# A change to a kernel

A Trainium2 kernel in raw Bass. Each change is traced through the code before it is run; then its result is given, and at the end why.

## The inputs

From the reference program:

~~~python
D_MODEL = 1024
BATCH = 1
SEQ = 256
DEPTH = 2
N_MIXERS = 2
N_ATTN_LAYERS = (DEPTH + 1) // 2
N_HGRN_LAYERS = DEPTH // 2
DILATED_GROUPS = ((128, 1), (512, 4), (2048, 16))
N_GROUPS = len(DILATED_GROUPS)
ATTN_HEADS = 8
ATTN_HEAD_DIM = D_MODEL // ATTN_HEADS
ATTN_WIDTH = ATTN_HEADS * ATTN_HEAD_DIM
NUM_BUCKETS = 32
MAX_DISTANCE = 2048
HGRN_HEADS = 8
HGRN_KDIM = 128
HGRN_VDIM = D_MODEL // HGRN_HEADS
HGRN_FWD = HGRN_HEADS * HGRN_KDIM
HGRN_CHUNK = 64
FFN_HIDDEN = ((8 * D_MODEL // 3 + 255) // 256) * 256
RMS_EPS = 1e-6
kernel_name = "hybrid_dilated_attn_hgrn2_swiglu_adaln"
_drawn_inputs = setup_inputs
def setup_inputs(seed: int = 0) -> dict:
    key = jax.random.key(seed)
    ks = jax.random.split(key, 20)
    f32 = jnp.float32
    def nrm(k, shape, fan_in, mult=1.0):
        return jax.random.normal(k, shape, f32) * (mult * fan_in ** -0.5)
    def gain(k, shape):
        return 1.0 + 0.05 * jax.random.normal(k, shape, f32)
    return {
        "x": jax.random.normal(ks[0], (BATCH, SEQ, D_MODEL), f32),
        "c": jax.random.normal(ks[1], (BATCH, D_MODEL), f32),
        "rel_bias": 0.5 * jax.random.normal(ks[2], (NUM_BUCKETS, N_GROUPS * ATTN_HEADS), f32),
        "ada_w": nrm(ks[3], (DEPTH, D_MODEL, 6 * D_MODEL), D_MODEL, 0.5),
        "ada_b": 0.02 * jax.random.normal(ks[4], (DEPTH, 6 * D_MODEL), f32),
        "norm_mix": gain(ks[5], (DEPTH, D_MODEL)),
        "norm_ffn": gain(ks[6], (DEPTH, D_MODEL)),
        "attn_w_qkv": nrm(ks[7], (N_ATTN_LAYERS, D_MODEL, N_GROUPS * 3 * ATTN_WIDTH), D_MODEL),
        "attn_w_out": nrm(ks[8], (N_ATTN_LAYERS, ATTN_WIDTH, D_MODEL), ATTN_WIDTH),
        "attn_q_gain": gain(ks[9], (N_ATTN_LAYERS, N_GROUPS, ATTN_HEAD_DIM)),
        "attn_k_gain": gain(ks[10], (N_ATTN_LAYERS, N_GROUPS, ATTN_HEAD_DIM)),
        "hgrn_w_in": nrm(ks[11], (N_HGRN_LAYERS, D_MODEL, 2 * HGRN_FWD + 2 * D_MODEL), D_MODEL),
        "hgrn_w_out": nrm(ks[12], (N_HGRN_LAYERS, D_MODEL, D_MODEL), D_MODEL),
        "hgrn_gnorm": gain(ks[13], (N_HGRN_LAYERS, HGRN_VDIM)),
        "hgrn_lower_bounds": jax.random.normal(ks[14], (DEPTH, HGRN_FWD), f32),
        "ffn_w1": nrm(ks[15], (DEPTH, D_MODEL, FFN_HIDDEN), D_MODEL),
        "ffn_w3": nrm(ks[16], (DEPTH, D_MODEL, FFN_HIDDEN), D_MODEL),
        "ffn_w2": nrm(ks[17], (DEPTH, FFN_HIDDEN, D_MODEL), FFN_HIDDEN),
    }
def setup_inputs(seed=0):
    import zlib
    import numpy as np
    out = dict(_drawn_inputs(seed))
    spreads = {}
    factors = {'norm_mix': 4.039,
     'attn_q_gain': 8.0,
     'attn_k_gain': 8.0,
     'hgrn_gnorm': 5.375,
     'hgrn_lower_bounds': 3.429,
     'norm_ffn': 3.932}
    for name, (base, spread) in spreads.items():
        noise = np.random.default_rng([zlib.crc32(name.encode()), seed]).standard_normal(out[name].shape)
        drawn = base * np.exp(spread * noise) if base else spread * noise
        out[name] = __import__('jax').numpy.asarray(drawn.astype(out[name].dtype))
    for name, factor in factors.items():
        out[name] = (out[name] * factor).astype(out[name].dtype)
    return out
~~~

## The kernel

This version passes the check below. Parts that the changes do not touch are left out, as marked.

~~~python
from contextlib import ExitStack
import numpy as np
import concourse.bass as bass
from concourse import mybir
ALU = mybir.AluOpType
ACT = mybir.ActivationFunctionType
AX_X = mybir.AxisListType.X
F32 = mybir.dt.float32
F32R = mybir.dt.float32r
I32 = mybir.dt.int32
P = 128
SEQ = 256
D = 1024
KC = D // P
# ... lines 15 to 17 left out
NG = len(GROUPS)
# ... lines 19 to 22 left out
NF = F // FC
EPS = 1e-6
MASKED = -1e30
UNIT = 2048
RAW = 6
# ... lines 28 to 32 left out
ADA_COLS = D
FIRST = 8
# ... lines 35 to 46 left out
UNITS = M_FFN1 + 3 * NF
# ... lines 48 to 74 left out
def hybrid_trunk(nc, a, out):
    TABLE = 2 * P + P - 1
    GH = NG * HEADS
    with ExitStack() as ctx:
# ... lines 79 to 82 left out
        bank = [ctx.enter_context(nc.psum_tensor(f"bank{i}", [P, 512], F32)) for i in range(8)]
        ring_at = -(-nc.sbuf_base // 32) * 32
        ring = sb("ring", [P, RAW * UNIT])
        raw = nc.alloc_sbuf_tensor_at("raw", [P, RAW, UNIT], F32, offset=ring_at)
        wlo = nc.alloc_sbuf_tensor_at("wlo", [P, RAW, UNIT], F32R, offset=ring_at)
# ... lines 88 to 93 stand in the diff
        oT_hi = sb("oT_hi", [P, KC, SEQ], F32R)
        oT_lo = sb("oT_lo", [P, KC, SEQ], F32R)
        gate = sb("gate", [P, 2, D])
        ident = sb("ident", [P, P])
        ones = sb("ones", [P, P])
        rows = sb("rows", [80, P])
        cols = sb("cols", [P, 80])
        cact = sb("cact", [P, KC])
        mod_a = sb("mod_a", [P, 2, 2, KC])
# ... lines 103 to 105 left out
        small = sb("small", [P, 64])
# ... lines 107 to 118 left out
        hT = part(0, [KC, SEQ])
        xn = part(3072, [T, D])
        first_w = [part(at, [ADA_COLS]) for at in (2048, 5120, 6144, 7168, 8192, 11264, 12288, 13312)]
# ... lines 122 to 127 left out
        bias = part(12800, [2, NG, SEQ])
# ... lines 129 to 148 left out
        spare_hi = {M_FFN0 + 1: nc.alloc_sbuf_tensor_at("spare0", [P, UNIT], F32R, offset=arena_at + 4 * 9216),
                    M_IN + 1: nc.alloc_sbuf_tensor_at("spare1", [P, UNIT], F32R, offset=arena_at + 4 * 7168),
                    M_FFN1 + 1: nc.alloc_sbuf_tensor_at("spare2", [P, UNIT], F32R, offset=arena_at + 4 * 6144)}
        def split_of(m):
            second = [n for n in sorted(spare_hi) if n <= m]
            return ("split_second", len(second)) if m in spare_hi else ("split", m + 1 - len(second))
        def hi_of(m):
            return spare_hi[m][:, :] if m in spare_hi else whi[:, m % SPL, :]
        def first_shift(kc):
            c = (48 if kc >= 4 else 56) + kc % 4
            return small[:, c:c + 1]
# ... lines 160 to 162 left out
        raw_in = [sem(f"raw_in{i}") for i in range(RAW)]
        ada_in = [sem(f"ada_in{i}") for i in range(ADA_RING)]
        first_in = [sem(f"first_in{i}") for i in range(2 * FIRST)]
        bias_in = [sem(f"bias_in{i}") for i in range(2)]
        names = """x_in c_in rows_in masks_in rel_in tab_out out_done half_in
# ... lines 168 to 175 stand in the diff
            att_s att_m att_nm att_p att_rs att_pn att_tr pt_ev att_pv ot_hi ot_ev
            f_sil f_hid f_tr f_hi f_lo
            yres_t y_first y_half newton
            r_nat r_tr r_tev r_fg r_k r_ln r_lk r_S r_G r_D r_E r_q r_mm r_A r_zero r_X r_o r_oev r_osq r_ored r_oln r_orstd
            r_on r_otr r_ohi r_olo""".split()
        s = {n: sem(n) for n in names}
        block = ctx.enter_context(nc.Block())
        def cols_of(w, c0, n, k0, nk):
            return w.rearrange("(k p) n -> p k n", p=P)[:, k0:k0 + nk, c0:c0 + n]
        def pieces(m):
            if m < M_OUT0:
                pr, j = divmod(m, QU)
                j = ORDER0[j] if pr == 0 else j
                w = a["attn_w_qkv"][0]
                col = lambda g, which: (3 * g + which) * D + pr * 256
                if j == 8:
                    return [(cols_of(w, col(2, 2), 256, 0, 8), 8, 0, 256)]
                k0 = 4 * (j % 2)
                left, right = ((j // 2, 0), (j // 2, 1)) if j < 6 else ((0, 2), (1, 2))
                return [(cols_of(w, col(*left), 256, k0, 4), 4, 0, 256), (cols_of(w, col(*right), 256, k0, 4), 4, 256, 256)]
            if M_IN <= m < M_OUT1:
                c, j = divmod(m - M_IN, 2)
                first = [1024, 0, 1536, 512, 2048, 2560, 3072, 3584][c]
                return [(cols_of(a["hgrn_w_in"][0], first, 512, 4 * j, 4), 4, 0, 512)]
            for base, w in ((M_OUT0, a["attn_w_out"][0]), (M_OUT1, a["hgrn_w_out"][0])):
                if base <= m < base + 4:
                    return [(cols_of(w, 0, 1024, 2 * (m - base), 2), 2, 0, 1024)]
            layer, r = (0, m - M_FFN0) if m < M_IN else (1, m - M_FFN1)
            kind, j = ffn_step(r)
            if kind == 2:
                return [(cols_of(a["ffn_w2"][layer], 0, 1024, 2 * j, 2), 2, 0, 1024)]
            return [(cols_of(a["ffn_w1"][layer], j * FC, FC, 4 * kind, 4), 4, 0, FC),
                    (cols_of(a["ffn_w3"][layer], j * FC, FC, 4 * kind, 4), 4, FC, FC)]
# ... lines 209 to 227 left out
        for m in range(UNITS):
            came[m % RAW] += 16 * len(pieces(m))
            need.append(came[m % RAW])
        def load_bias(sp, h):
            if h >= 2:
                sp.wait_ge(s["att_nm"], 2 * (h - 1))
            skewed = bass.AP(scratch.tensor, h * TABLE, [[1, P], [HEADS * TABLE, NG], [1, SEQ]])
            sp.dma_start(bias[:, h % 2], skewed).then_inc(bias_in[h % 2], 16)
        @block.sync
# ... lines 237 to 246 stand in the diff
                if m >= RAW:
                    sp.wait_ge(s["pe_unit"], m - RAW + 1)
# ... lines 249 to 273 stand in the diff
                load_unit(m)
                if m == RAW - 1:
                    sp.wait_ge(s["tab_cp"], 1)
# ... lines 277 to 283 stand in the diff
                for h in range(2, HEADS):
                    if m == QU * (h // 2 + 1) + 4 * (h % 2):
                        load_bias(sp, h)
            for b in range(2 * T):
                t, c = divmod(b, 2)
                sp.wait_ge(s["res"], 4 * 3 + b + 1)
                sp.dma_start(out[0, t * P:(t + 1) * P, c * 512:(c + 1) * 512], x[:, t, c * 512:(c + 1) * 512]
                             ).then_inc(s["out_done"], 16)
            sp.wait_ge(s["out_done"], 16 * 2 * T)
        @block.gpsimd
        def _(pool):
            pool.memset(ident[:], 0.0).then_inc(s["pool_setup"], 1)
            pool.memset(ones[:], 1.0).then_inc(s["pool_setup"], 1)
# ... lines 297 to 299 left out
            pool.affine_select(out=ident[:], in_=ident[:], compare_op=ALU.not_equal, fill=1.0, base=0,
                               pattern=[[-1, P]], channel_multiplier=1).then_inc(s["pool_setup"], 1)
            pool.memset(tiny[:], 1e-37).then_inc(s["pool_setup"], 1)
            for name, r0, nr in ROWS:
                src = a[name].rearrange(ROW_AP[name], d=P)
                pool.dma_start(rows[r0:r0 + nr, :], src).then_inc(s["rows_in"], 16)
            src = a["ada_b"][0:1, 0:2 * D].rearrange("a (k d) -> (a k) d", d=P)
            pool.dma_start(rows[BIAS0:BIAS0 + 2 * KC, :], src).then_inc(s["rows_in"], 16)
# ... lines 308 to 310 left out
                               a["rel_bias"][:, g * HEADS:(g + 1) * HEADS]).then_inc(s["rel_in"], 16)
            pool.dma_start(rel3[NG * BUCKETS:, :], a["mask_rows"]).then_inc(s["rel_in"], 16)
            pool.dma_start(tabw, a["distance_table"]).then_inc(s["rel_in"], 16)
            def ada_load(n):
                layer, b, k = n // (ADA_BLOCKS * KC), n // KC % ADA_BLOCKS, n % KC
# ... lines 316 to 322 stand in the diff
                    pool.wait_ge(s["ada_zero"], blk - 1)
# ... lines 324 to 330 stand in the diff
                               ).then_inc(ada_in[n % ADA_RING], 16)
            def split_second(m):
                pool.wait_ge(s["rounded"], m + 1)
                pool.tensor_tensor(wlo[:, m % RAW, :], raw[:, m % RAW, :], hi_of(m).bitcast(F32), ALU.subtract
# ... lines 335 to 388 left out
        LATE = 4 * (PAIRS - 1)
# ... lines 390 to 395 left out
        def probs(J):
            if J == LATE + 2:
                return part(6144, [768]), part(6912, [768])
            at = 384 if J == LATE + 1 else 0
# ... lines 400 to 413 left out
        def _(pe):
            def unit(m, lhs_hi, lhs_lo, nk, k0, n, dst, first, last, tiles=range(T), tile_done=None, ks=None,
                     cols=None, block_done=None, high=(), low=()):
                w = [v.rearrange("p (k n) -> p k n", k=nk) for v in (hi_of(m), wlo[:, m % RAW, :])]
                def product(lhs, w, t, start, stop):
                    for k in ks or range(nk):
                        for c in cols or range(len(dst[t])):
                            mm = nc.tensor.matmul(dst[t][c][:, 0:n], lhs[:, k0 + k, t * P:(t + 1) * P],
                                                  w[:, k, c * 512:c * 512 + n],
                                                  start=start and k == 0, stop=stop and k == nk - 1)
                    return mm
                pe.wait_ge(s["rounded"], m + 1)
                for name, value in high:
                    pe.wait_ge(s[name], value)
                for t in tiles:
# ... lines 429 to 436 left out
                    mm = product(lhs_lo, w[0], t, False, last)
                    if t == 0 and tile_done is not None:
                        mm.then_inc(s[tile_done], 1)
                if block_done is not None:
                    mm.then_inc(s[block_done], 1)
                if t == T - 1 and (ks is None or nk - 1 in ks) and cols is None:
                    mm.then_inc(s["pe_unit"], 1)
            def norm_t(q, t):
                if q and t:
                    pe.wait_ge(s["ada_ev"], pv[1])
                for g in range(2):
                    pe.wait_ge(s["xn_s"], 4 * q + 2 * t + g - 1 if q else t + 1)
                    for k in range(4):
                        c = (4 * g + k) * P
                        mm = nc.tensor.transpose(bank[4 + 2 * t + g][:, k * P:(k + 1) * P], xn[:, t, c:c + P], ident[:])
                    mm.then_inc(s["xn_tr"], 1)
            def first_units(q, m, dst):
                for t in range(T):
# ... lines 455 to 464 left out
                    unit(m + 2, hT_hi, hT_lo, 4, 0, 512, third, True, False, tiles=(0,), ks=(0, 1))
                    norm_t(q, 1)
                    unit(m + 2, hT_hi, hT_lo, 4, 0, 512, third, False, False, tiles=(0,), ks=(2, 3))
            pv = [0, 0]
            def reduce_task(r):
                blk, kind, half = TASKS[r]
                pe.wait_ge(s["ada_used"], KC * (blk - 1))
                if r:
                    pe.wait_ge(s["ada_ev"], r)
# ... lines 474 to 476 left out
                src = acc[:, blk % 2, :]
                if kind == "row":
                    mm = nc.tensor.matmul(bank[7][:], ones[:], src[:, half:half + 512], start=True, stop=True)
                else:
                    for j in range(kind):
# ... lines 482 to 517 stand in the diff
                w = [v.rearrange("p (k n) -> p k n", k=4) for v in (hi_of(m), wlo[:, m % RAW, :])]
                def product(lhs, w, t, start, stop, ks=range(4)):
                    for k in ks:
# ... lines 521 to 531 stand in the diff
                    pe.wait_ge(s["xn_hi"], 2 * half + 1)
                    product(hT_hi, w[0], 0, True, False)
                pe.wait_ge(s["xn_lo"], 2 * half + 1)
# ... lines 535 to 547 stand in the diff
            half_unit(1)
            pe.wait_ge(s["h0_raw"], 4)
            half_unit(2)
            def qkv_unit(m):
                if m < 6:
                    half_unit(m)
                    return
                pr, j = divmod(m, QU)
# ... lines 556 to 563 left out
                nk, w = (8, 256) if j == 8 else (4, 512)
                unit(m, hT_hi, hT_lo, nk, 0 if j == 8 else 4 * (j % 2), w, [[bank[b]], [bank[b + 1]]],
                     j % 2 == 0, j % 2 == 1 or j == 8)
            def qk_transposes(n, which):
# ... lines 568 to 572 left out
                elif which:
                    pe.wait_ge(s["mod_ev"], 2)
                for h in range(2):
                    for t in range(T):
                        c = t * 512 + (2 * which + h) * P
                        mm = nc.tensor.transpose(qk_bank(n, which)[:, h * SEQ + t * P:h * SEQ + (t + 1) * P],
                                                 qkn[:, n % 2, c:c + P], ident[:])
                mm.then_inc(s["qk_tr"], 1)
            def att_scores(J):
# ... lines 582 to 586 left out
                if J == LATE + 1:
                    pe.wait_ge(s["ot_ev"], LATE)
                    pe.wait_ge(s["ada_ev"], pv[1])
# ... lines 590 to 592 left out
                for g in range(NG):
                    dst = score_bank(J)[:, g * w:(g + 1) * w] if (g + 1) * w <= 512 else wide_bank(J)[:, 0:w]
                    base = hh * SEQ
                    mm = nc.tensor.matmul(dst, qT[:, pr % 2, g, base + qt * P:base + (qt + 1) * P],
                                          kT[:, pr % 2, g, base:base + w], start=True, stop=True)
                mm.then_inc(s["att_s"], 1)
            def att_transposes(J):
                qt = head_tile(J)[1]
                pe.wait_ge(s["att_pn"], J + 1)
                for i in range(len(blocks_of(qt))):
                    dst = score_bank(J) if i < 4 else wide_bank(J)
                    mm = nc.tensor.transpose(dst[:, i % 4 * P:(i % 4 + 1) * P], probs(J)[0][:, i * P:(i + 1) * P],
                                             ident[:])
                mm.then_inc(s["att_tr"], 1)
            def att_values(J):
# ... lines 608 to 613 left out
                if pv[1]:
                    pe.wait_ge(s["ada_ev"], pv[1])
                pv[0] = J + 1
                todo = blocks_of(qt)
                for i, (g, kt) in enumerate(todo):
                    c = g * 256 + hh * P
                    mm = nc.tensor.matmul(out_bank(J), vN[:, pr % 2, kt, c:c + P], probs(J)[1][:, i * P:(i + 1) * P],
                                          start=i == 0, stop=i == len(todo) - 1)
                mm.then_inc(s["att_pv"], 1)
# ... lines 623 to 773 left out
            def rec_values(half, t):
# ... lines 775 to 778 left out
                for h in range(4):
                    c = slice(h * P, (h + 1) * P)
                    v = slice(half * 512 + h * P, half * 512 + (h + 1) * P)
                    mm = nc.tensor.matmul(mixed_bank(half, t)[:, c], Am[:, t, c], rV[:, t, v], start=True, stop=t == 0)
                    if t:
                        mm = nc.tensor.matmul(mixed_bank(half, t)[:, c], Am[:, 2, c], rV[:, 0, v], start=False, stop=True)
                mm.then_inc(s["r_o"], 1)
            def rec_out_transposes(half, t):
                pe.wait_ge(s["r_on"], 2 * half + t + 1)
                for h in range(4):
                    mm = nc.tensor.transpose(mixed_bank(half, t)[:, h * P:(h + 1) * P],
                                             rV[:, t, (4 * half + h) * P:(4 * half + h + 1) * P], ident[:])
                mm.then_inc(s["r_otr"], 1)
# ... lines 792 to 832 left out
        def _(act):
            count = {}
            def copy(dst, src):
                return nc.scalar.activation(dst, src, ACT.Copy)
            def round_unit(m):
                if m >= UNITS:
                    return
                act.wait_ge(raw_in[m % RAW], need[m])
                if m >= SPL and m not in spare_hi:
                    act.wait_ge(s["pe_unit"], m - SPL + 1)
                copy(hi_of(m), raw[:, m % RAW, :]).then_inc(s["rounded"], 1)
            def ada_row(r):
                blk, _, half = TASKS[r]
                layer, what = divmod(blk, ADA_BLOCKS)
                act.wait_ge(s["ada_red"], r + 1)
                copy(gate[:, what // 5, half:half + 512], bank[7][:]).then_inc(s["ada_ev"], 1)
            def rsqrt(dst, src, ln_sem, out_sem, n, scale, bias=eps[:, 0:1]):
                nc.scalar.activation(dst, src, ACT.Ln, bias=bias, scale=scale).then_inc(s[ln_sem], 1)
                act.wait_ge(s[ln_sem], n + 1)
                nc.scalar.activation(dst, dst, ACT.Exp, scale=-0.5).then_inc(s[out_sem], 1)
            def norm_stats(q, t):
                if q:
                    n = 4 * q + 2 * t - 2
                    for c in range(2):
                        act.wait_ge(s["res"], 4 * (q - 1) + 2 * t + c + 1)
                        act.wait_ge(s["xn_ssq"], n + c)
                        nc.scalar.activation(part(2048, [512]), x[:, t, c * 512:(c + 1) * 512], ACT.Square,
                                             accum_out=small[:, t + 8 * c:t + 8 * c + 1]).then_inc(s["xn_ssq"], 1)
                        act.wait_ge(s["xn_ssq"], n + c + 1)
                        if c == 0:
                            nc.scalar.activation(small[:, 10 + t:11 + t], small[:, t:t + 1], ACT.Identity,
                                                 bias=eps[:, 0:1], scale=1.0 / D).then_inc(s["xn_b"], 1)
# ... lines 865 to 868 left out
                act.wait_ge(s["x_in"], 16)
# ... lines 870 to 872 left out
                nc.scalar.activation(sq[:, :, :].rearrange("p a b -> p (a b)"), x[:, t], ACT.Square,
                                     accum_out=small[:, t:t + 1]).then_inc(s["xn_ssq"], 1)
                act.wait_ge(s["xn_ssq"], t + 1)
                rsqrt(small[:, 2 + t:3 + t], small[:, t:t + 1], "xn_ln", "xn_rstd", t, 1.0 / D)
            def norm_round(q, t):
                layer, sub = q // 2, q % 2
                cut = slice(t * P, (t + 1) * P)
                act.wait_ge(s["xn_tr"], 4 * q + 2 * t + 2)
                for kc in range(4, KC):
                    if kc == 6:
                        act.wait_ge(s["xn_aff"], 2 * (q - 1) + t + 1)
                        copy(hT_hi[:, 0:4, cut], hT[:, 0:4, cut]).then_inc(s["xn_hi"], 1)
                    i = nc.scalar.activation(hT[:, kc, cut], bank[5 + 2 * t][:, (kc - 4) * P:(kc - 3) * P],
                                             ACT.Identity, bias=mod_b[:, layer, sub, kc:kc + 1],
                                             scale=mod_a[:, layer, sub, kc:kc + 1])
                i.then_inc(s["xn_aff_s"], 1)
                act.wait_ge(s["xn_aff_s"], 2 * (q - 1) + t + 1)
# ... lines 890 to 896 stand in the diff
            nc.scalar.preload_act_table_set("natural_log_exp_and_others")
            for t in range(T):
                norm_stats(0, t)
                if t == 0:
                    act.wait_ge(s["newton"], 3)
                    nc.scalar.activation(xn[:, 0], x[:, 0], ACT.Copy, scale=small[:, 2:3]).then_inc(s["xn_s"], 1)
            act.wait_ge(s["newton"], 6)
            nc.scalar.activation(xn[:, 1], x[:, 1], ACT.Copy, scale=small[:, 3:4]).then_inc(s["xn_s"], 1)
            for t in range(T):
                for g in range(2):
                    act.wait_ge(s["xn_tr"], 2 * t + g + 1)
                    copy(hT[:, 4 * g:4 * g + 4, t * P:(t + 1) * P],
# ... lines 909 to 925 stand in the diff
                    act.wait_ge(s["qk_red"], n)
                b = chunk_bank(5 * (n // 3) + n % 3)
                for t in range(T):
                    i = nc.scalar.activation(sq[:, t], bank[b + t][:], ACT.Square)
                i.then_inc(s["qk_sq"], 1)
            def qk_rsqrt(n):
# ... lines 932 to 934 left out
                rsqrt(small[:, 16:24], small[:, 8:16], "qk_ln", "qk_rstd", n, 1.0 / P)
            def qk_evac(n, which):
                pr, g = divmod(n, 3)
# ... lines 938 to 941 left out
                dst, src = view((qT, kT)[which][:, pr % 2, g, :]), view(qk_bank(n, which)[:])
                if which == 0:
                    src = src[:, :, ::-1]
                nc.scalar.activation(dst, src, ACT.Copy, scale=gains[:, which * NG + g:which * NG + g + 1]
                                     ).then_inc(s["qk_tev"], 1)
            def v_evac(pr, c):
                n = 5 * pr + 3 + c
                act.wait_ge(s["pe_unit"], chunk_end(n))
# ... lines 950 to 956 left out
            def att_exp(J):
                act.wait_ge(s["att_nm"], J + 1)
                pr_ = probs(J)[0]
                nc.scalar.activation(pr_, pr_, ACT.Exp, bias=stat(J, 2), accum_out=stat(J, 3)).then_inc(s["att_p"], 1)
# ... lines 961 to 970 left out
            def att_out(J):
                h, qt = head_tile(J)
                act.wait_ge(s["att_pv"], J + 1)
                copy(oT_hi[:, h, qt * P:(qt + 1) * P], out_bank(J)[:, ::-1]).then_inc(s["ot_hi"], 1)
# ... lines 975 to 1069 left out
            def rec_out(half):
# ... lines 1071 to 1075 left out
                for t in range(T):
                    copy(rV[:, t, half * 512:(half + 1) * 512], mixed_bank(half, t)[:]).then_inc(s["r_oev"], 1)
# ... lines 1078 to 1081 left out
            def rec_out_round(half, t):
                act.wait_ge(s["r_otr"], 2 * half + t + 1)
                nc.scalar.activation(oT_hi[:, 4 * half:4 * half + 4, t * P:(t + 1) * P],
                                     mixed_bank(half, t)[:].rearrange("p (h t) -> p h t", t=P), ACT.Copy,
                                     scale=cols[:, GNORM0:GNORM0 + 1]).then_inc(s["r_ohi"], 1)
            def rec_transposed(n):
                half = n // 2
                act.wait_ge(s["r_tr"], n + 1)
                dst = rq[half] if n % 2 else rk[half]
# ... lines 1091 to 1098 left out
            def rec_log(half):
# ... lines 1100 to 1104 left out
                nc.scalar.activation(forget, rk[half], ACT.Ln, bias=tiny[:, 0:1]).then_inc(s["r_lk"], 1)
            def rec_chunk(c):
                act.wait_ge(s["pe_unit"], M_IN + 2 * c + 2)
# ... lines 1108 to 1112 left out
                for t in range(T):
                    src = bank[b + t][:]
# ... lines 1115 to 1158 left out
        def _(dve):
            def fp(v):
                return v.bitcast(F32)
            def split_unit(m):
                if m >= UNITS:
                    return
                dve.wait_ge(s["rounded"], m + 1)
                nc.vector.tensor_tensor(wlo[:, m % RAW, :], raw[:, m % RAW, :], fp(hi_of(m)), ALU.subtract
                                        ).then_inc(s["split"], 1)
            def ada_op(n):
                blk, k = divmod(n, KC)
                dve.wait_ge(ada_in[n % ADA_RING], 16 * ((n - 2 * KC) // ADA_RING + 1))
                if k == 0:
                    dve.wait_ge(s[f"adab_in{blk % 2}"], 16 * (blk // 2))
                if n > 2 * KC:
                    dve.wait_ge(s["ada_used"], n - 2 * KC)
                nc.vector.scalar_tensor_tensor(out=acc[:, blk % 2], in0=ada_w[:, n % ADA_RING], scalar=cact[:, k:k + 1],
                                               in1=acc[:, blk % 2], op0=ALU.mult, op1=ALU.add
# ... lines 1177 to 1203 stand in the diff
                cut = slice(t * P, (t + 1) * P)
                for kc in range(4 * half, 4 * half + 4):
                    i = nc.vector.tensor_scalar(hT[:, kc, cut], hT[:, kc, cut], mod_a[:, 0, 0, kc:kc + 1],
                                                first_shift(kc), ALU.mult, ALU.add)
                i.then_inc(s["h0_aff"], 1)
            def first_rest(half, t):
                dve.wait_ge(s["xn_hi"], 2 * half + t + 1)
                v = lambda y: y[:, 4 * half:4 * half + 4, t * P:(t + 1) * P]
                nc.vector.tensor_tensor(v(hT_lo), v(hT), fp(v(hT_hi)), ALU.subtract).then_inc(s["xn_lo"], 1)
            def ada_evac(r):
                blk, kind, half = TASKS[r]
                layer = blk // ADA_BLOCKS
                dve.wait_ge(s["ada_red"], r + 1)
                src = bank[7][:, 0:KC]
                what = blk % ADA_BLOCKS
# ... lines 1219 to 1224 left out
                i.then_inc(s["ada_ev"], 1)
# ... lines 1226 to 1231 left out
            def refine(y, ss, n, c, inv):
                v, w = small[:, c:c + n], small[:, c + n:c + 2 * n]
                nc.vector.tensor_scalar(v, ss, -0.5 * inv, -0.5 * EPS, ALU.mult, ALU.add)
                nc.vector.tensor_tensor(w, y, y, ALU.mult).then_inc(s["newton"], 1)
                dve.wait_ge(s["newton"], done[0] + 1)
                nc.vector.tensor_tensor(w, w, v, ALU.mult).then_inc(s["newton"], 1)
# ... lines 1238 to 1245 left out
            def norm_scale(q, t):
# ... lines 1247 to 1256 left out
                nc.vector.tensor_tensor(w, w, v, ALU.mult).then_inc(s["newton"], 1)
# ... lines 1258 to 1262 left out
                for g in range(2):
                    cut = slice(g * 512, (g + 1) * 512)
                    nc.vector.tensor_scalar(xn[:, t, cut], x[:, t, cut], y, None, ALU.mult).then_inc(s["xn_s"], 1)
# ... lines 1266 to 1273 left out
            def norm_rest(q, t):
                for g in range(2):
                    dve.wait_ge(s["xn_hi"], 4 * q + 2 * t + g + 1)
                    v = lambda y: y[:, 4 * g:4 * g + 4, t * P:(t + 1) * P]
                    nc.vector.tensor_tensor(v(hT_lo), v(hT), fp(v(hT_hi)), ALU.subtract).then_inc(s["xn_lo"], 1)
# ... lines 1279 to 1290 left out
            def residual(q, last_unit, blocks):
                g = gate[:, q % 2, :]
                for b in blocks:
                    t, c = divmod(b, 2)
# ... lines 1295 to 1298 left out
                    elif b == 2:
                        dve.wait_ge(s["pe_unit"], last_unit + 1)
                    cut = slice(c * 512, (c + 1) * 512)
                    n = 4 * q + b
                    if n >= 2:
                        dve.wait_ge(s["res"], n - 1)
                    nc.vector.tensor_tensor(sq[:, b % 2], bank[b][:], g[:, cut], ALU.mult).then_inc(s["yres_t"], 1)
# ... lines 1306 to 1317 stand in the diff
            nc.vector.tensor_scalar(cols[:, GAIN0:GAIN0 + NG], cols[:, GAIN0:GAIN0 + NG], float(P) ** -0.5, None,
# ... lines 1319 to 1326 stand in the diff
            first_affine(0, 1)
            first_rest(0, 0)
            first_rest(0, 1)
            split_unit(0)
# ... lines 1331 to 1345 stand in the diff
                    dve.wait_ge(s["qk_rstd"], n)
                nc.vector.tensor_reduce(small[:, 8:16], sq[:, :, :].rearrange("p t (h d) -> p (t h) d", d=P), AX_X,
                                        ALU.add).then_inc(s["qk_red"], 1)
            def qk_normalise(n):
# ... lines 1350 to 1354 left out
                refine(small[:, 16:24], small[:, 8:16], 8, 32, 1.0 / P)
                b = chunk_bank(5 * (n // 3) + n % 3)
                for t in range(T):
                    r = small[:, 16 + 4 * t:20 + 4 * t].rearrange("p (h o) -> p h o", o=1).to_broadcast([P, 4, P])
                    i = nc.vector.tensor_tensor(qkn[:, n % 2, t * 512:(t + 1) * 512].rearrange("p (h d) -> p h d", d=P),
                                                bank[b + t][:].rearrange("p (h d) -> p h d", d=P), r, ALU.mult)
                i.then_inc(s["qk_norm"], 1)
            def att_max(J):
# ... lines 1363 to 1370 left out
                if qt:
# ... lines 1372 to 1375 left out
                    nc.vector.tensor_tensor_reduce(pr_[:, 512:768], wide_bank(J)[:, 0:256], bias[:, h % 2, 2, :], 1.0,
                                                   -3e38, ALU.add, ALU.max, stat(J, 1)).then_inc(s["att_m"], 1)
# ... lines 1378 to 1395 left out
            def att_out(J):
                h, qt = head_tile(J)
                dve.wait_ge(s["ot_hi"], J + 1)
                cut = slice(qt * P, (qt + 1) * P)
# ... lines 1400 to 1502 left out
            def rec_take(half, o):
# ... lines 1504 to 1508 left out
                if o < 2:
                    dst = Am[:, o].rearrange("p (h t) -> p h t", h=4)
                    v = lambda y: y
                else:
                    n = gh(o - 1)
                    dst = Am[:, 0:2].rearrange("p t (g b two h) -> p (t g) b two h", g=4, two=2, h=n)[:, :, :, 1, :]
# ... lines 1515 to 1525 left out
            def rec_gate(half, t):
# ... lines 1527 to 1532 left out
                for h in range(4):
                    cut = slice((4 * half + h) * P, (4 * half + h + 1) * P)
# ... lines 1535 to 1538 left out
            def rec_out_rest(half, t):
                dve.wait_ge(s["r_ohi"], 2 * half + t + 1)
                cut = slice(t * P, (t + 1) * P)
                nc.vector.scalar_tensor_tensor(out=oT_lo[:, 4 * half:4 * half + 4, cut],
# ... lines 1543 to 1545 left out
                                               op0=ALU.mult, op1=ALU.subtract).then_inc(s["r_olo"], 1)
# ... lines 1547 to 1576 left out
            split_unit(M_OUT1 + 3)
            for t in range(T):
                rec_out_rest(1, t)
            split_unit(M_FFN1)
            ffn(1, M_FFN1)
            residual(3, UNITS - 1, range(4))
ROWS = [("norm_mix", 8, 16), ("norm_ffn", 24, 16), ("attn_q_gain", 40, 3), ("attn_k_gain", 43, 3),
        ("hgrn_lower_bounds", 46, 16), ("hgrn_gnorm", 62, 1)]
ROW_AP = {"norm_mix": "a (k d) -> (a k) d", "norm_ffn": "a (k d) -> (a k) d",
          "attn_q_gain": "a g d -> (a g) d", "attn_k_gain": "a g d -> (a g) d",
          "hgrn_lower_bounds": "a (k d) -> (a k) d", "hgrn_gnorm": "a d -> a d"}
BIAS0 = 63
NROWS = BIAS0 + 2 * KC
# ... lines 1590 to 1595 stand in the diff
    return sum(1 for t in TASKS if t[0] <= block)
def tasks_at(m):
    late = {3: [7], 14: [8], 15: [9], 23: [10]}
    return {12: [0], 14: [1], 19: [2], 23: [3], 27: [4], 28: [5], 32: [6]}.get(m, []) + late.get(m - M_FFN0, [])
HGRN_TASK = 11
# ... lines 1601 to 1609 left out
    half, first = (0, 5) if step < 10 else (1, 10)
# ... lines 1611 to 1632 left out
~~~

## The check

Each version is built for the chip and then run in the instruction-level simulator with its race detector on. The run must end, and the outputs must be finite and agree with the reference within bounds. A version can fail by a data race, a semaphore race, a deadlock, NaN or inf, wrong values, a read of memory that it has not written, or a refusal by the build. The simulator fills memory that was never written with NaN and refuses most reads of bytes that still belong to an earlier tile.

## Change 1, to the kernel above

~~~diff
--- before.py
+++ after.py
@@ -88,6 +88,7 @@
         whi = sb("whi", [P, SPL, UNIT], F32R)
         ada_w = sb("ada_w", [P, ADA_RING, ADA_COLS])
         acc = sb("acc", [P, 2, ADA_COLS])
+        cact32 = acc[:, 0, 256:512].rearrange("p (k o) -> p k o", o=32)
         x = sb("x", [P, T, D])
         hT_hi = sb("hT_hi", [P, KC, SEQ], F32R)
         hT_lo = sb("hT_lo", [P, KC, SEQ], F32R)
@@ -168,8 +169,8 @@
             rounded split split_second pe_unit half_rounded
             pool_setup
             c_t cols_t cols_s cact_s lbd_s lb_s
-            first_sum first_mm mod_red mod_sum mod_ev
-            ada_used ada_red ada_ev adab_in0 adab_in1 ada_zero h0_raw h0_aff
+            half3_in first_sum first_mm cact_w mod_copy mod_red mod_sum mod_ev
+            ada_used ada_red ada_ev adab_in0 adab_in1 ada_zero h0_raw h0_aff h0_aff_s
             tab_mm tab_cp
             xn_ssq xn_b xn_ln xn_rstd xn_s xn_tr xn_aff xn_aff_s xn_hi xn_lo res
             qk_sq qk_red qk_ln qk_rstd qk_norm qk_tr qk_tev v_ev
@@ -237,10 +238,8 @@
         def _(sp):
             def first_load(n):
                 blk, k = divmod(n, KC)
-                if blk and k == KC - 1:
-                    sp.wait_ge(s["first_mm"], 1)
-                elif blk:
-                    sp.wait_ge(s["first_sum"], k + 1)
+                if blk:
+                    sp.wait_ge(s["first_mm"], k + 1)
                 sp.dma_start(first_w[k].rearrange("p (w c) -> p w c", w=2),
                              halves(a["ada_w"][0, k * P:(k + 1) * P, :], blk)).then_inc(first_in[n], 16)
             def load_unit(m):
@@ -249,25 +248,28 @@
                 for src, nk, c0, n in pieces(m):
                     slot = raw[:, m % RAW, :].rearrange("p (k n) -> p k n", k=nk)
                     sp.dma_start(slot[:, :, c0:c0 + n], src).then_inc(raw_in[m % RAW], 16)
+            def load_by_halves(m):
+                for k in range(0, 4, 2):
+                    for src, nk, c0, n in pieces(m):
+                        slot = raw[:, m, :].rearrange("p (k n) -> p k n", k=nk)
+                        sp.dma_start(slot[:, k:k + 2, c0:c0 + n], src[:, k:k + 2, :]
+                                     ).then_inc(raw_in[m] if k else s["half3_in" if m else "half_in"], 16)
             sp.dma_start(rows[0:KC, :], a["c"].rearrange("a (k d) -> (a k) d", d=P)).then_inc(s["c_in"], 16)
             for n in range(2):
                 first_load(n)
             sp.dma_start(x[:], a["x"][0].rearrange("(t p) d -> p t d", p=P)).then_inc(s["x_in"], 16)
             for n in range(2, KC):
                 first_load(n)
-            for k in range(0, 4, 2):
-                for src, nk, c0, n in pieces(0):
-                    slot = raw[:, 0, :].rearrange("p (k n) -> p k n", k=nk)
-                    sp.dma_start(slot[:, k:k + 2, c0:c0 + n], src[:, k:k + 2, :]
-                                 ).then_inc(raw_in[0] if k else s["half_in"], 16)
+            load_by_halves(0)
             first_load(KC)
             load_unit(1)
-            for n in range(KC + 1, KC + 5):
+            first_load(KC + 1)
+            first_load(KC + 2)
+            load_unit(2)
+            for n in range(KC + 3, 2 * KC):
                 first_load(n)
-            load_unit(2)
-            for n in range(KC + 5, 2 * KC):
-                first_load(n)
-            for m in range(3, UNITS):
+            load_by_halves(3)
+            for m in range(4, UNITS):
                 if m == M_FFN0 + 8:
                     sp.wait_ge(s["att_nm"], 2 * HEADS)
                     sp.dma_start(levels, a["pair_masks"][:, P:]).then_inc(s["masks_in"], 16)
@@ -277,7 +279,7 @@
                     sp.dma_start(scratch, tabT).then_inc(s["tab_out"], 16)
                 if m in (RAW + 2, RAW + 3):
                     sp.wait_ge(s["tab_out"], 16)
-                    sp.wait_ge(s["first_sum"], 2 * KC - 1)
+                    sp.wait_ge(s["first_mm"], 2 * KC - SUMMED)
                     load_bias(sp, m - RAW - 2)
                 if m == 20:
                     sp.dma_start(diagonal[:], a["pair_masks"][:, 0:P]).then_inc(s["masks_in"], 16)
@@ -316,7 +318,7 @@
                 if k == 0:
                     blk = ADA_BLOCKS * layer + b
                     if blk < 4:
-                        pool.wait_ge(s["mod_red"], blk - 1)
+                        pool.wait_ge(s["mod_red"], 2)
                     else:
                         pool.wait_ge(s["ada_red"], tasks_until(blk - 2))
                     pool.memset(acc[:, blk % 2], 0.0).then_inc(s["ada_zero"], 1)
@@ -324,7 +326,7 @@
                     pool.dma_start(acc[0:1, blk % 2, :], a["ada_b"][layer:layer + 1, b * ADA_COLS:(b + 1) * ADA_COLS]
                                    ).then_inc(s[f"adab_in{blk % 2}"], 16)
                 if n == 2 * KC:
-                    pool.wait_ge(s["first_sum"], 2 * KC - 1)
+                    pool.wait_ge(s["first_mm"], 2 * KC - SUMMED)
                 if n >= 2 * KC + ADA_RING:
                     pool.wait_ge(s["ada_used"], n - 2 * KC - ADA_RING + 1)
                 pool.dma_start(ada_w[:, n % ADA_RING], a["ada_w"][layer, k * P:(k + 1) * P, b * ADA_COLS:(b + 1) * ADA_COLS]
@@ -482,36 +484,50 @@
                         mm = nc.tensor.matmul(bank[7][:, j:j + 1], src[:, j * P:(j + 1) * P], ones[:, 0:1],
                                               start=True, stop=True)
                 mm.then_inc(s["ada_red"], 1)
-            def first_reduce(half, dst):
-                pe.wait_ge(s["first_sum"], KC * (half + 1) - 1)
-                for j in range(KC):
-                    mm = nc.tensor.matmul(dst[:, j:j + 1], acc[:, half, j * P:(j + 1) * P], ones[:, 0:1],
-                                          start=True, stop=True)
+            def quarters(dst, left, right, start, stop):
+                for r in range(4):
+                    mm = nc.tensor.matmul(dst[32 * r:32 * r + 32, 0:256], left, right[:, r * 256:(r + 1) * 256],
+                                          start=start, stop=stop)
+                return mm
+            def first_chunk(n, start=False, stop=False):
+                half, k = divmod(n, KC)
+                pe.wait_ge(first_in[n], 16)
+                mm = quarters(bank[7 if half else 3], cact32[:, k, :], first_w[k], start, stop)
+                mm.then_inc(s["first_mm"], 1)
+            def first_columns(half, dst):
+                pe.wait_ge(s["mod_copy"], half + 1)
+                for i in range(2):
+                    mm = nc.tensor.transpose(dst[:, 256 + i * P:256 + (i + 1) * P], acc[:, half, i * P:(i + 1) * P], ident[:])
                 mm.then_inc(s["mod_red"], 1)
-            def keep_clock(n):
+            def keep_clock(n, b=0):
                 for _ in range(n):
-                    nc.tensor.matmul(bank[0][:], ident[:], x[:, 0, 0:512], start=True, stop=True)
+                    nc.tensor.matmul(bank[b][:], ident[:], ones[:, 0:1].to_broadcast([P, 512]), start=True, stop=True)
             pe.wait_ge(s["c_in"], 16)
             pe.wait_ge(s["pool_setup"], 5)
             nc.tensor.transpose(bank[0][:, 0:KC], rows[0:KC, :], ident[0:KC, 0:KC]).then_inc(s["c_t"], 1)
+            pe.wait_ge(s["cact_w"], 1)
+            first_chunk(0, start=True)
+            first_chunk(1)
+            keep_clock(3)
             pe.wait_ge(s["rows_in"], 16 * (len(ROWS) + 1))
             nc.tensor.transpose(bank[1][:, 0:NROWS], rows[0:NROWS, :], ident[0:NROWS, 0:NROWS]).then_inc(s["cols_t"], 1)
-            pe.wait_ge(s["cact_s"], 1)
-            pe.wait_ge(s["x_in"], 16)
-            keep_clock(2)
+            first_chunk(2)
+            keep_clock(1)
+            first_chunk(3)
             norm_t(0, 0)
             keep_clock(1)
+            first_chunk(4)
+            keep_clock(1)
+            first_chunk(5)
             norm_t(0, 1)
+            keep_clock(1)
+            first_chunk(6)
             pe.wait_ge(s["rel_in"], 16 * 5)
             nc.tensor.matmul(bank[2][0:GH, 0:TABLE], rel3, tabw, start=True, stop=True).then_inc(s["tab_mm"], 1)
             keep_clock(1)
-            pe.wait_ge(first_in[KC - 1], 16)
-            for j in range(KC):
-                mm = nc.tensor.matmul(bank[3][:, KC + j:KC + j + 1], first_w[KC - 1][:, j * P:(j + 1) * P],
-                                      cact[:, KC - 1:KC], start=True, stop=True)
-            mm.then_inc(s["first_mm"], 1)
-            first_reduce(0, bank[3])
-            keep_clock(1)
+            first_chunk(7, stop=True)
+            first_columns(0, bank[3])
+            keep_clock(2)
             def half_unit(m):
                 half, n = divmod(m, 3)
                 b = chunk_bank(n)
@@ -521,11 +537,11 @@
                         mm = nc.tensor.matmul(bank[b + t][:], lhs[:, 4 * half + k, t * P:(t + 1) * P], w[:, k, :],
                                               start=start and half == 0 and k == 0, stop=stop and half == 1 and k == 3)
                     return mm
-                if m == 0:
-                    pe.wait_ge(s["half_rounded"], 1)
-                    pe.wait_ge(s["xn_hi"], 1)
+                if m in (0, 3):
+                    pe.wait_ge(s["half_rounded"], half + 1)
+                    pe.wait_ge(s["xn_hi"], 2 * half + 1)
                     product(hT_hi, w[0], 0, True, False, ks=(0, 1))
-                    pe.wait_ge(s["rounded"], 1)
+                    pe.wait_ge(s["rounded"], m + 1)
                     product(hT_hi, w[0], 0, False, False, ks=(2, 3))
                 else:
                     pe.wait_ge(s["rounded"], m + 1)
@@ -535,13 +551,29 @@
                 product(hT_lo, w[0], 0, False, False)
                 pe.wait_ge(s["xn_hi"], 2 * half + 2)
                 product(hT_hi, w[0], 1, True, False)
+                if m == 3:
+                    pe.wait_ge(s["split"], m + 1)
+                    product(hT_hi, w[1], 0, False, True)
+                    pe.wait_ge(s["xn_lo"], 2 * half + 2)
+                    product(hT_lo, w[0], 1, False, False)
+                    product(hT_hi, w[1], 1, False, True).then_inc(s["pe_unit"], 1)
+                    return
                 pe.wait_ge(s["xn_lo"], 2 * half + 2)
                 product(hT_lo, w[0], 1, False, False)
                 if m == 2:
-                    first_reduce(1, bank[7])
+                    first_chunk(KC + SUMMED, start=True)
                 pe.wait_ge(s["split"], m + 1)
                 product(hT_hi, w[1], 0, False, True)
+                if m == 2:
+                    for k in range(SUMMED + 1, KC - 1):
+                        first_chunk(KC + k)
+                    pe.wait_ge(s["first_sum"], SUMMED)
+                    quarters(bank[7], ones[:, 0:32], acc[:, 1], False, False)
                 product(hT_hi, w[1], 1, False, True).then_inc(s["pe_unit"], 1)
+                if m == 2:
+                    first_chunk(2 * KC - 1, stop=True)
+                    first_columns(1, bank[7])
+                    keep_clock(2, 6)
             half_unit(0)
             pe.wait_ge(s["tab_cp"], 1)
             pe.wait_ge(s["mod_sum"], 1)
@@ -890,7 +922,7 @@
                 copy(hT_hi[:, 4:8, cut], hT[:, 4:8, cut]).then_inc(s["xn_hi"], 1)
             def first_round(half, t):
                 cut = slice(t * P, (t + 1) * P)
-                act.wait_ge(s["h0_aff"], 2 * half + t + 1)
+                act.wait_ge(s["h0_aff"], t + 1)
                 copy(hT_hi[:, 4 * half:4 * half + 4, cut], hT[:, 4 * half:4 * half + 4, cut]).then_inc(s["xn_hi"], 1)
             act.wait_ge(s["c_t"], 1)
             nc.scalar.activation(cact[:], bank[0][:, 0:KC], ACT.Silu).then_inc(s["cact_s"], 1)
@@ -909,17 +941,31 @@
                          bank[4 + 2 * t + g][:].rearrange("p (k t) -> p k t", k=4)).then_inc(s["h0_raw"], 1)
             act.wait_ge(s["tab_mm"], 1)
             copy(tabT, bank[2][0:GH, 0:TABLE]).then_inc(s["tab_cp"], 1)
-            act.wait_ge(s["half_in"], 32)
-            copy(whi[:, 0, 0:UNIT // 2], raw[:, 0, 0:UNIT // 2]).then_inc(s["half_rounded"], 1)
-            act.wait_ge(raw_in[0], 32)
-            copy(whi[:, 0, UNIT // 2:], raw[:, 0, UNIT // 2:]).then_inc(s["rounded"], 1)
+            def round_halves(m):
+                act.wait_ge(s["half3_in" if m else "half_in"], 32)
+                copy(whi[:, m, 0:UNIT // 2], raw[:, m, 0:UNIT // 2]).then_inc(s["half_rounded"], 1)
+                act.wait_ge(raw_in[m], 32)
+                copy(whi[:, m, UNIT // 2:], raw[:, m, UNIT // 2:]).then_inc(s["rounded"], 1)
+            def second_half_tile():
+                def affine(dst, kc):
+                    return nc.scalar.activation(dst[:, kc, P:2 * P], hT[:, kc, P:2 * P], ACT.Identity,
+                                                bias=first_shift(kc), scale=mod_a[:, 0, 0, kc:kc + 1])
+                act.wait_ge(s["mod_ev"], 2)
+                for kc in range(4, KC):
+                    i = affine(hT_hi, kc)
+                i.then_inc(s["h0_aff_s"], 1)
+                act.wait_ge(s["h0_aff_s"], 1)
+                act.wait_ge(s["xn_hi"], 3)
+                for kc in range(4, KC):
+                    i = affine(hT, kc)
+                i.then_inc(s["xn_hi"], 1)
+            round_halves(0)
             first_round(0, 0)
             first_round(0, 1)
             round_unit(1)
             round_unit(2)
-            round_unit(3)
-            first_round(1, 0)
-            first_round(1, 1)
+            round_halves(3)
+            second_half_tile()
             def qk_square(n):
                 act.wait_ge(s["pe_unit"], chunk_end(5 * (n // 3) + n % 3))
                 if n:
@@ -1177,27 +1223,24 @@
                                                ).then_inc(s["ada_used"], 1)
             def first_sum(blk, k):
                 dve.wait_ge(first_in[KC * blk + k], 16)
-                n = blk * (KC - 1) + k
                 if k == 0:
                     nc.vector.tensor_scalar(acc[:, blk], first_w[k], cact[:, k:k + 1], None, ALU.mult
                                             ).then_inc(s["first_sum"], 1)
                     return
-                dve.wait_ge(s["first_sum"], n)
+                dve.wait_ge(s["first_sum"], k)
                 nc.vector.scalar_tensor_tensor(out=acc[:, blk], in0=first_w[k], scalar=cact[:, k:k + 1], in1=acc[:, blk],
                                                op0=ALU.mult, op1=ALU.add).then_inc(s["first_sum"], 1)
             def first_modulation(half):
+                b = bank[7 if half else 3]
+                dve.wait_ge(s["first_mm"], 2 * KC - SUMMED if half else KC)
+                nc.vector.tensor_copy(acc[:, half, 0:256], b[:, 0:256]).then_inc(s["mod_copy"], 1)
                 dve.wait_ge(s["mod_red"], half + 1)
                 at = 48 if half else 56
-                src = bank[7][:, 0:KC]
-                if half == 0:
-                    src = small[:, 48:56]
-                    nc.vector.tensor_reduce(src, bank[3][:, 0:2 * KC].rearrange("p (s j) -> p j s", j=KC), AX_X, ALU.add
-                                            ).then_inc(s["mod_sum"], 1)
-                    dve.wait_ge(s["mod_sum"], 1)
-                b = cols[:, BIAS0:BIAS0 + 2 * KC].rearrange("p (w h c) -> p w h c", w=2, h=2)[:, :, half, :]
-                v = lambda y: y.rearrange("p (w c) -> p w c", w=2)
-                nc.vector.tensor_tensor(v(small[:, at:at + KC]), v(src), b, ALU.add).then_inc(s["mod_sum"], 1)
-                dve.wait_ge(s["mod_sum"], half + 2)
+                bias_cols = cols[:, BIAS0:BIAS0 + 2 * KC].rearrange("p (w h r i) -> p w h r i", w=2, h=2, i=2)[:, :, half]
+                out = small[:, at:at + KC].rearrange("p (w r i) -> p w r i", w=2, i=2)
+                parts = b[:, 256:512].rearrange("p (i w r x) -> p w r i x", i=2, w=2, x=32)[:, :, :, :, 0]
+                nc.vector.tensor_tensor(out, parts, bias_cols, ALU.add).then_inc(s["mod_sum"], 1)
+                dve.wait_ge(s["mod_sum"], half + 1)
                 scale_gain(0, 0, small[:, at + 4:at + 8], 4 * half, 4).then_inc(s["mod_ev"], 1)
                 dve.wait_ge(s["mod_ev"], half + 1)
             def first_affine(half, t):
@@ -1306,12 +1349,11 @@
                     dve.wait_ge(s["yres_t"], n + 1)
                     nc.vector.tensor_tensor(x[:, t, cut], x[:, t, cut], sq[:, b % 2], ALU.add).then_inc(s["res"], 1)
             dve.wait_ge(s["cact_s"], 1)
-            first_sum(0, 0)
-            first_sum(0, 1)
+            dve.wait_ge(s["cact_s"], 1)
+            nc.vector.tensor_copy(cact32, cact[:, :].rearrange("p (k o) -> p k o", o=1).to_broadcast([P, KC, 32])
+                                  ).then_inc(s["cact_w"], 1)
             norm_refine(0, 0)
-            first_sum(0, 2)
             norm_refine(0, 1)
-            first_sum(0, 3)
             dve.wait_ge(s["cols_t"], 1)
             nc.vector.tensor_copy(cols[:, 0:NROWS], bank[1][:, 0:NROWS]).then_inc(s["cols_s"], 1)
             dve.wait_ge(s["cols_s"], 1)
@@ -1319,8 +1361,6 @@
                                     ALU.mult).then_inc(s["cols_s"], 1)
             nc.vector.tensor_tensor(lbd[:], cols[:, LB0 + KC:LB0 + 2 * KC], cols[:, LB0:LB0 + KC], ALU.subtract
                                     ).then_inc(s["lbd_s"], 1)
-            for k in range(4, KC - 1):
-                first_sum(0, k)
             first_modulation(0)
             dve.wait_ge(s["h0_raw"], 4)
             first_affine(0, 0)
@@ -1331,15 +1371,22 @@
             first_sum(1, 0)
             first_sum(1, 1)
             split_unit(1)
-            for k in range(2, KC):
+            first_sum(1, 2)
+            first_sum(1, 3)
+            split_unit(2)
+            for k in range(4, SUMMED):
                 first_sum(1, k)
-            split_unit(2)
             first_modulation(1)
+            cut = slice(0, P)
+            for kc in range(4, KC):
+                i = nc.vector.tensor_scalar(hT_hi[:, kc, cut], hT[:, kc, cut], mod_a[:, 0, 0, kc:kc + 1],
+                                            first_shift(kc), ALU.mult, ALU.add)
+            i.then_inc(s["xn_hi"], 1)
             first_affine(1, 0)
-            first_affine(1, 1)
+            dve.wait_ge(s["h0_aff"], 3)
             first_rest(1, 0)
+            split_unit(3)
             first_rest(1, 1)
-            split_unit(3)
             def qk_reduce(n):
                 dve.wait_ge(s["qk_sq"], n + 1)
                 if n:
@@ -1590,6 +1637,7 @@
 NORM0, GAIN0, LB0, GNORM0 = 8, 40, 46, 62
 def halves(v, blk):
     return v.rearrange("p (w h c) -> p w h c", w=ADA_BLOCKS, h=2)[:, 0:2, blk, :]
+SUMMED = 5
 TASKS = [(blk, kind, c0) for blk in range(2, 2 * ADA_BLOCKS)
          for kind, c0 in ([("row", 0), ("row", 512)] if blk % ADA_BLOCKS in (2, 5) else [(KC, 0)])]
 def tasks_until(block):
~~~

### Trace

1. The diff, hunk by hunk.
 - `cact32` is a view of `acc[:, 0, 256:512]`, shape [P, 8, 32].
 - New semaphores: `half3_in`, `cact_w`, `mod_copy`, `h0_aff_s`.
 - `first_load` for blk 1 waits `first_mm >= k + 1`.
 - `load_by_halves` serves units 0 and 3, and the load order changes.
 - The bias load and the gpsimd `n == 2 * KC` load wait `first_mm >= 2*KC - SUMMED` = 11. The `acc` memset waits `mod_red >= 2`.
 - PE: `quarters`, `first_chunk`, `first_columns`; `keep_clock` takes a bank; `half_unit` changes for units 2 and 3.
 - ACT: `round_halves`, `second_half_tile`.
 - DVE: `first_sum` covers blk 1 only, k 0..4; `first_modulation` is rewritten; `hT_hi` half 1 tile 0 is written by DVE.

2. `first_mm` count. Half 0 issues chunks 0..7, giving 8. Half 1 issues `first_chunk(KC + SUMMED)` = 13, then `range(6, 7)` gives 14, then 15: three more, total 11 = 16 - 5. All increments come from PE in order, so the count agrees. Chunk 15 follows the `quarters(... acc[:, 1])` matmul, so 11 covers that too.

3. Slot reuse in `first_w`. Load 8+k waits `first_mm >= k+1`; chunk k is the (k+1)th increment. For k=7 the wait is 8. DVE no longer reads half-0 chunks, so PE is the only reader. The slots sit in the arena; the `sq`, `xn` and `hT` placements are partly hidden and unchanged here. The later reuse of those bytes by bias waits `first_mm >= 11`. Do the DVE reads of chunks 8..12 precede that? PE waits `first_sum >= 5` before the `acc` matmul, and chunk 15 follows it, so yes.

4. Does deadlock lurk in the load order? SP waits only on `first_mm` from chunks 0..7. Chunk 7 follows `norm_t(0,1)`, the table matmul and `rel_in`; these need x, rows and gpsimd loads, all issued earlier or on another queue. Load 15 waits `first_mm >= 8`, then unit 3 is issued. PE reaches `half_unit(2)` without unit 3. Chunk 13 needs load 13, which waits `first_mm >= 6`. This closes.

5. `cact32` lifetime. DVE writes it after `cact_s`; PE waits `cact_w >= 1`. `first_modulation(0)` copies to `acc[:, 0, 0:256]`, disjoint from columns 256..511. Half 1 uses `acc[:, 1]` and still reads `cact32`. The `acc[:, 0]` memset for blk 2 waits `mod_red >= 2`, after the last transposes and so after chunk 15. For blk 3 (`acc[:, 1]`) the wait is also 2; its reads by the second transposes end there. Nothing was in `acc` before: first write is DVE's.
 Is blk 2's DVE `ada_op` held until `adab_in0`? That wait is `16 * (blk // 2)` = 16, as before; the bias DMA follows the memset.

6. Operands of `quarters`: `left` is [128, 32] fp32, `right` [128, 256], output partitions 32r..32r+31, columns 0..255. M is 32, tile column by output start partition; legal. Each quadrant has its own zero region, so four starts in bank 3 do not disturb each other. Accumulation across chunks: `start` only on chunk 0 per quadrant. Other matmuls interleaving in bank 3? `norm_t` uses banks 4..7: bank `4+2t+g`, so t=1 uses 6 and 7. Table uses bank 2, `cols_t` bank 1, `keep_clock` bank 0. Bank 3 is free.
 Bank 7 for half 1: the norm transpose data there was read by ACT's `h0_raw` 4, which PE waits before `half_unit(2)`. Chunk 13 comes within `half_unit(2)`. Closed.

7. Do half-unit matmuls share banks 3 or 7? `chunk_bank(n)` is hidden; three chunks of two banks, and `first_reduce(1, bank[7])` previously lay at the same place, so bank 7 is outside units 0..2. `keep_clock(2, 6)` writes bank 6: last read by ACT's copy with `h0_raw` 3, waited as 4. If chunks 0..2 take banks 0..5, bank 6 is free. Bank 3 before `half_unit(1)` carries `mod_sum >= 1`, where previously `mod_sum` rose first at the tensor_reduce, the last reader of bank 3. Now `mod_sum` 1 is the tensor_tensor reading bank 3, the only other reader after the copy. Matches.

8. `keep_clock` into bank 0 after `c_t`: the Silu reads bank 0. The first `keep_clock(3)` follows `first_chunk(0)`, after `cact_w`, which follows `cact_s`. Closed. Its moving operand is `ones` broadcast with step 0, fp32; `pool_setup >= 5` covers it. The keep_clock after `first_columns` has no reader, then unit 0 starts with `start=True`, same engine.

9. PE writes against DVE in bank 3. DVE copies columns 0..255 after `first_mm >= 8`; PE's transposes wait `mod_copy >= 1`, and DVE reads after `mod_red`. For bank 7 likewise, `mod_copy >= 2`, `first_mm >= 11`. Transposes are [128,128] fp32 in columns 256 and 384. Transposes with start flags clear the bank's bits, but accumulation has ended.

 Row layout: column block w*512+h-half... `first_w` is 1024 wide: w (2) × c (512). Quarter r covers 256 columns: w = r//2, inner 256 = r%2. After transpose, dst[p, 256 + i*128 + q] = acc[q, i*128+p], q = 32*r + x. The view `(i w r x)` with w=2, r=2, x=32 at x=0 gives value for column 512w + 256r + 128i + p. Bias view `(w h r i)` has block 4h + 2r + i. Output `(w r i)`. Consistent. ACC replication: `cact32` repeats 32 columns, so every row in a quadrant equals the sum.

10. Half-1 sum. DVE products for k 0..4 sit in `acc[:, 1]`, per-partition; `ones[:, 0:32]` sums over partitions, neither start nor stop. The half-1 start is chunk 13 and stop is chunk 15. DVE's copy into `acc[:, 1, 0:256]` waits `first_mm` 11, after PE read `acc`. Closed. The gpsimd `ada_w` load is likewise behind 11.

11. AP rank: `parts` drops x giving [P, w, r, i], three free dims, w stride 64, r 32, i 128. `bias_cols` with h dropped: w 8, r 2, i 1. Within four dims. `scale_gain` reads `small[at+4..]` after `mod_sum >= half+1`; increments total one each, matching.

12. Semaphore `xn_hi` mixed engines. ACT: `first_round(0,0)`, `(0,1)` give 1, 2. DVE's half-1 tile 0 gives 3; ACT's tile 1 waits `xn_hi >= 3` before its second affine, whose completion gives 4. Could DVE's 3 arrive before ACT's 2? DVE did `first_rest(0,1)` after waiting `xn_hi >= 2`, so no. PE waits `xn_hi >= 3` and `>= 4`. But 4 marks the hT write; `hT_hi` was finished at `h0_aff_s`, waited before. Ordered. Later `norm_rest` counts start at 4q.

13. `h0_aff`: DVE increments for (0,0), (0,1), (1,0), total 3; `dve.wait_ge(s["h0_aff"], 3)` then `first_rest(1,0)` subtracts `hT_hi`, after `xn_hi >= 3`. `first_affine(1,0)` writes hT in place behind the preceding DVE op's read of hT, with no wait between; in issue order `hT_hi` read the raw values. ACT tile 1: reads raw hT for kc 4..7 into `hT_hi`, waits itself, then in-place. `first_rest(1,1)` waits `xn_hi >= 4`. hT_hi equals rounding of the same affine computed on the same engine, so the remainder is small.
 Does raw hT reach DVE in order? `h0_raw >= 4` was waited.

14. Is `mod_ev >= 2` sufficient for ACT's `first_shift` and `mod_a`? `small` was written under `mod_sum` 2, waited by DVE earlier. Later uses `mod_ev >= 2` unchanged.

15. Unit 3 halves. `raw_in[3]` receives only the second-half pieces, 2×16 = 32; `need[3]` = 32. Unit 9 then needs 64. Same total? First-half pieces go to `half3_in`. ORDER0 must place a two-piece unit at slot 3, since `half_unit` treats all six as 4-deep; 32 matches. `whi[:, 3]` requires SPL > 3; `hi_of(3)` uses `3 % SPL`. SPL is left out. Formerly `round_unit(3)` waited `pe_unit >= 3-SPL+1` if SPL ≤ 3. Is SPL 3 possible? Then `whi[:, 3]` would be out of range at build; the author's index cannot be checked against the hidden line.

16. PE's wait on `half_rounded >= 2` with xn_hi 3 precedes reading. For m=3 the branch continues into `xn_lo >= 3`, then `product(hT_lo, w[0], 0)`; `xn_hi >= 4`; `split >= 4`. `split` is incremented by DVE after `first_rest(1,0)`, before `first_rest(1,1)`. The latter needs `xn_hi` 4 from ACT, which needs nothing from DVE later than its 3. No cycle.
 DVE order: `split_unit(2)` before `first_modulation(1)` needs `rounded` 3 only. PE in unit 2 waits `first_sum >= 5`, issued by DVE after `split_unit(2)`; PE waits `split >= 3` first. No cycle.

17. Accumulation in bank 7 is interleaved with unit-2 products in other banks. Bias row in `cols`: DVE waits `cols_s` 1 before use. `first_sum(1,0)` waits `cact`'s writer earlier through `cact_s`.

18. The riskiest access is `cact32` inside `acc[:, 0]`, closed by `mod_red >= 2` before the memset. The mixed `xn_hi` is closed by `first_rest(0, 1)` and ACT's wait for 3. No fault follows from the printed lines; hidden `SPL` and `chunk_bank` leave a remainder. The forecast is a pass.

Verdict before the run: it passes the check (chance of passing: 72 in 100).

### Result

The version passed the check. It also gave the right result on a Trainium2 chip.

## Why change 1 passed

A near version failed with a semaphore race:

~~~text
SemaphoreRace: SP (I-92) increments semaphore 133:half_in from 32 to 48 and is not ordered after Activation (I-5671)'s wait for it >= 32, which can be met by SP (I-68) (incremented it to 16), SP (I-69) (incremented it to 32) and also by SP (I-69) (incremented it to 32) and this update: on hardware the wait may pass after either.
~~~

From that version to this one:

~~~diff
--- before.py
+++ after.py
@@ -170,5 +170,5 @@
             pool_setup
             c_t cols_t cols_s cact_s lbd_s lb_s
-            first_sum first_mm cact_w mod_copy mod_red mod_sum mod_ev
+            half3_in first_sum first_mm cact_w mod_copy mod_red mod_sum mod_ev
             ada_used ada_red ada_ev adab_in0 adab_in1 ada_zero h0_raw h0_aff h0_aff_s
             tab_mm tab_cp
@@ -254,5 +254,5 @@
                         slot = raw[:, m, :].rearrange("p (k n) -> p k n", k=nk)
                         sp.dma_start(slot[:, k:k + 2, c0:c0 + n], src[:, k:k + 2, :]
-                                     ).then_inc(raw_in[m] if k else s["half_in"], 16)
+                                     ).then_inc(raw_in[m] if k else s["half3_in" if m else "half_in"], 16)
             sp.dma_start(rows[0:KC, :], a["c"].rearrange("a (k d) -> (a k) d", d=P)).then_inc(s["c_in"], 16)
             for n in range(2):
@@ -943,5 +943,5 @@
             copy(tabT, bank[2][0:GH, 0:TABLE]).then_inc(s["tab_cp"], 1)
             def round_halves(m):
-                act.wait_ge(s["half_in"], 64 if m else 32)
+                act.wait_ge(s["half3_in" if m else "half_in"], 32)
                 copy(whi[:, m, 0:UNIT // 2], raw[:, m, 0:UNIT // 2]).then_inc(s["half_rounded"], 1)
                 act.wait_ge(raw_in[m], 32)
~~~

The weak point is the completion count of the first halves of units 0 and 3. `load_by_halves` sends two pieces per half, each adding 16, so ACT's `round_halves(0)` needs exactly 32.

In the near version both units raised `half_in`. The message has ACT's wait for `>= 32` and an SP increment from 32 to 48 that is not ordered after it. That increment is unit 3's first piece, since unit 0's two first-half pieces bring `half_in` only to 32. Nothing holds `load_by_halves(3)` behind ACT's wait or behind the two increments that it counts: SP's earlier waits are on `first_mm`, at most 8, and PE's chunk 7 does not depend on `round_halves(0)`, which ACT issues after the `tab_cp` copy. Engine completions from unit 3 could therefore fill the count while unit 0's data was still landing.

The DMA page of the Trainium skill states the rule: two DMAs in flight on one semaphore can satisfy a wait early, so each in-flight slot needs its own.

`s["half3_in" if m else "half_in"]`, in both the increment and the wait, separates them: each semaphore receives 32 in all and is awaited at 32. The second halves are already apart on `raw_in[0]` and `raw_in[3]`; unit 9, the next user of `raw_in[3]`, waits for `pe_unit >= 4`.

The trace in hindsight. Step 15 came nearest to the deciding place: it counted 32 on `raw_in[3]` and noted that "First-half pieces go to half3_in". It did not ask whether SP could start unit 3 before ACT had passed unit 0's wait, so the risk that `half3_in` removes was neither stated nor closed by a reason; step 18 named `cact32` as the riskiest access instead. Step 4 held the needed fact, that SP waits only on `first_mm` there. Steps 7 and 15 rested on the left-out `chunk_bank` and `SPL`. The pass settles both for the check: `whi[:, 3]` exists, and the half-1 sums in bank 7 and the clock matmuls in bank 6 meet no conflicting access.

To carry over. When a change splits a second load into parts that are counted like an earlier one, check whether its DMAs are ordered after the earlier wait or after the increments that it counts. If they are ordered after neither, giving each load its own semaphore separates them, and so does adding that order; a larger value in the later wait alone does not.
